# Earlier input and weight prefetch across phase boundaries, a new query-tile order in attention, and the staging of the first gated-linear-attention weight units

A Trainium2 kernel in raw Bass, reviewed for correctness before it was run.

## The reference

~~~python
import math
import jax, jax.numpy as jnp
from jax import lax
import numpy as np
D_MODEL = 1024
BATCH = 1
SEQ = 1024
DEPTH = 1
DEC_BATCH = 8
DEC_SEQ = 1
PAST_LEN = 2048
PAGE_SIZE = 128
MIX_WIDTH = D_MODEL
H_GLA = 4
DV_GLA = MIX_WIDTH // 2 // H_GLA
DK_GLA = DV_GLA // 2
GK_RANK = 16
GK_NORMALIZER = 16.0
GLA_CHUNK = 64
H_DIFF = 4
DV_DIFF = MIX_WIDTH // 2 // H_DIFF
DH_DIFF = DV_DIFF // 2
Q_BLOCK = 128
D_FF = 4 * D_MODEL
EPS = 1e-6
GLA_QK_W = H_GLA * DK_GLA
GLA_V_W = H_GLA * DV_GLA
DIFF_QK_W = H_DIFF * 2 * DH_DIFF
DIFF_V_W = H_DIFF * DV_DIFF
D_IN = 2 * GLA_QK_W + 2 * GLA_V_W + GK_RANK + 2 * DIFF_QK_W + DIFF_V_W
kernel_name = "hybrid_gla_diffattn_decode_step"
def _split_points():
    sizes = [GLA_QK_W, GLA_QK_W, GLA_V_W, GLA_V_W, GK_RANK, DIFF_QK_W, DIFF_QK_W, DIFF_V_W]
    return [int(s) for s in np.cumsum(sizes)[:-1]]
def rmsnorm(x, g):
    xf = x.astype(jnp.float32)
    r = lax.rsqrt(jnp.mean(xf * xf, axis=-1, keepdims=True) + EPS)
    return (xf * r).astype(x.dtype) * g
def gla_block(S, q, k, v, log_a):
    f32 = jnp.float32
    q = q.astype(f32); k = k.astype(f32); v = v.astype(f32)
    b = jnp.cumsum(log_a.astype(f32), axis=1)
    C = q.shape[1]
    causal = jnp.tril(jnp.ones((C, C), dtype=bool))
    expo = b[:, :, None] - b[:, None, :]
    decay = jnp.exp(jnp.where(causal[None, :, :, None, None], expo, -jnp.inf))
    attn = jnp.einsum('bthk,bshk,btshk->bhts', q, k, decay)
    o_intra = jnp.einsum('bhts,bshv->bthv', attn, v)
    o_inter = jnp.einsum('bthk,bhkv->bthv', q * jnp.exp(b), S)
    b_last = b[:, -1]
    k_dec = k * jnp.exp(b_last[:, None] - b)
    S_new = S * jnp.exp(b_last)[..., None] + jnp.einsum('bshk,bshv->bhkv', k_dec, v)
    return S_new, o_intra + o_inter
def gla_prompt(q, k, v, log_a):
    B, T = q.shape[:2]
    n = T // GLA_CHUNK
    def to_blocks(a):
        return a.reshape(B, n, GLA_CHUNK, *a.shape[2:]).swapaxes(0, 1)
    S0 = jnp.zeros((B, H_GLA, DK_GLA, DV_GLA), jnp.float32)
    S, o = lax.scan(lambda s, xs: gla_block(s, *xs), S0,
                    (to_blocks(q), to_blocks(k), to_blocks(v), to_blocks(log_a)))
    return S, o.swapaxes(0, 1).reshape(B, T, H_GLA, DV_GLA)
def diff_attn_prompt(q, k, v, lam):
    B, T = q.shape[:2]
    nb = T // Q_BLOCK
    scale = DH_DIFF ** -0.5
    qb = q.reshape(B, nb, Q_BLOCK, H_DIFF, 2, DH_DIFF).swapaxes(0, 1)
    kpos = jnp.arange(T)
    def one_block(args):
        i, qi = args
        s = jnp.einsum('bqhcd,bkhcd->bhcqk', qi, k).astype(jnp.float32) * scale
        qpos = i * Q_BLOCK + jnp.arange(Q_BLOCK)
        mask = kpos[None, :] <= qpos[:, None]
        p = jax.nn.softmax(jnp.where(mask, s, -jnp.inf), axis=-1)
        a = p[:, :, 0] - lam * p[:, :, 1]
        return jnp.einsum('bhqk,bkhv->bqhv', a.astype(v.dtype), v)
    o = lax.map(one_block, (jnp.arange(nb), qb))
    return o.swapaxes(0, 1).reshape(B, T, H_DIFF, DV_DIFF)
def diff_attn_sample(q, k_new, v_new, k_past, v_past, lam):
    Tn = q.shape[1]
    P = k_past.shape[1]
    scale = DH_DIFF ** -0.5
    s_past = jnp.einsum('bqhcd,bkhcd->bhcqk', q, k_past).astype(jnp.float32) * scale
    s_new = jnp.einsum('bqhcd,bkhcd->bhcqk', q, k_new).astype(jnp.float32) * scale
    causal = jnp.tril(jnp.ones((Tn, Tn), dtype=bool))
    s = jnp.concatenate([s_past, jnp.where(causal, s_new, -jnp.inf)], axis=-1)
    p = jax.nn.softmax(s, axis=-1)
    a = (p[:, :, 0] - lam * p[:, :, 1]).astype(v_new.dtype)
    return (jnp.einsum('bhqk,bkhv->bqhv', a[..., :P], v_past)
            + jnp.einsum('bhqk,bkhv->bqhv', a[..., P:], v_new))
def hybrid_layer(x, p, gla_fn, attn_fn, lambda_init):
    B, T, _ = x.shape
    h = rmsnorm(x, p['norm_mix_g'])
    z = jnp.einsum('btd,de->bte', h, p['w_in'])
    gq, gk, gv, gg, glr, dq, dk, dv = jnp.split(z, _split_points(), axis=-1)
    q_g = gq.reshape(B, T, H_GLA, DK_GLA) * (DK_GLA ** -0.5)
    k_g = gk.reshape(B, T, H_GLA, DK_GLA)
    v_g = gv.reshape(B, T, H_GLA, DV_GLA)
    gate_logit = jnp.einsum('btr,rk->btk', glr, p['w_gk2']) + p['b_gk']
    log_a = (jax.nn.log_sigmoid(gate_logit.astype(jnp.float32)) / GK_NORMALIZER).reshape(B, T, H_GLA, DK_GLA)
    S_new, o_g = gla_fn(q_g, k_g, v_g, log_a)
    o_g = rmsnorm(o_g.astype(x.dtype), p['gla_norm_g']) * jax.nn.silu(gg.reshape(B, T, H_GLA, DV_GLA))
    q_d = rmsnorm(dq.reshape(B, T, H_DIFF, 2, DH_DIFF), p['q_norm_g'])
    k_d = rmsnorm(dk.reshape(B, T, H_DIFF, 2, DH_DIFF), p['k_norm_g'])
    v_d = dv.reshape(B, T, H_DIFF, DV_DIFF)
    lam = (jnp.exp(jnp.sum((p['lambda_q1'] * p['lambda_k1']).astype(jnp.float32)))
           - jnp.exp(jnp.sum((p['lambda_q2'] * p['lambda_k2']).astype(jnp.float32)))
           + lambda_init)
    o_d = attn_fn(q_d, k_d, v_d, lam)
    o_d = rmsnorm(o_d, p['diff_norm_g']) * (1.0 - lambda_init)
    mix = jnp.concatenate([o_g.reshape(B, T, -1), o_d.reshape(B, T, -1).astype(o_g.dtype)], axis=-1)
    x = x + jnp.einsum('bte,ed->btd', mix, p['w_out'])
    h2 = rmsnorm(x, p['norm_ffn_g'])
    u = jnp.square(jax.nn.relu(jnp.einsum('btd,df->btf', h2, p['w_up'])))
    x = x + jnp.einsum('btf,fd->btd', u, p['w_down'])
    return x, k_d, v_d, S_new
def setup_inputs(seed: int = 0) -> dict:
    key = jax.random.key(seed)
    ks = jax.random.split(key, 24)
    f32 = jnp.float32
    n_pages = PAST_LEN // PAGE_SIZE
    n_pool = (DEC_BATCH * n_pages * 5) // 4
    nrm = lambda k, shape, s: jax.random.normal(k, shape, f32) * s
    gain = lambda k, n: 1.0 + 0.02 * jax.random.normal(k, (DEPTH, n), f32)
    page_table = jax.random.permutation(ks[5], n_pool)[: DEC_BATCH * n_pages]
    page_table = page_table.reshape(DEC_BATCH, n_pages).astype(jnp.int32)
    return {
        'x_prompt': nrm(ks[0], (BATCH, SEQ, D_MODEL), 1.0),
        'x_sample': nrm(ks[1], (DEC_BATCH, DEC_SEQ, D_MODEL), 1.0),
        'cache_k': nrm(ks[2], (DEPTH, n_pool, PAGE_SIZE, H_DIFF, 2, DH_DIFF), 1.0),
        'cache_v': nrm(ks[3], (DEPTH, n_pool, PAGE_SIZE, H_DIFF, DV_DIFF), 1.0),
        'page_table': page_table,
        'state_gla': nrm(ks[4], (DEPTH, DEC_BATCH, H_GLA, DK_GLA, DV_GLA), 0.5),
        'norm_mix_g': gain(ks[6], D_MODEL),
        'w_in': nrm(ks[7], (DEPTH, D_MODEL, D_IN), D_MODEL ** -0.5),
        'w_gk2': nrm(ks[8], (DEPTH, GK_RANK, GLA_QK_W), GK_RANK ** -0.5),
        'b_gk': nrm(ks[9], (DEPTH, GLA_QK_W), 0.01),
        'gla_norm_g': gain(ks[10], DV_GLA),
        'q_norm_g': gain(ks[11], DH_DIFF),
        'k_norm_g': gain(ks[12], DH_DIFF),
        'lambda_q1': nrm(ks[13], (DEPTH, DH_DIFF), 0.1),
        'lambda_k1': nrm(ks[14], (DEPTH, DH_DIFF), 0.1),
        'lambda_q2': nrm(ks[15], (DEPTH, DH_DIFF), 0.1),
        'lambda_k2': nrm(ks[16], (DEPTH, DH_DIFF), 0.1),
        'diff_norm_g': gain(ks[17], DV_DIFF),
        'w_out': nrm(ks[18], (DEPTH, MIX_WIDTH, D_MODEL), MIX_WIDTH ** -0.5),
        'norm_ffn_g': gain(ks[19], D_MODEL),
        'w_up': nrm(ks[20], (DEPTH, D_MODEL, D_FF), D_MODEL ** -0.5),
        'w_down': nrm(ks[21], (DEPTH, D_FF, D_MODEL), D_FF ** -0.5),
    }
def reference(x_prompt, x_sample, cache_k, cache_v, page_table, state_gla,
              norm_mix_g, w_in, w_gk2, b_gk, gla_norm_g, q_norm_g, k_norm_g,
              lambda_q1, lambda_k1, lambda_q2, lambda_k2, diff_norm_g, w_out,
              norm_ffn_g, w_up, w_down):
    Bd = x_sample.shape[0]
    past = page_table.shape[1] * PAGE_SIZE
    yp, ys = x_prompt, x_sample
    kp_l, vp_l, sp_l, ks_l, vs_l, ss_l = [], [], [], [], [], []
    for l in range(DEPTH):
        lambda_init = 0.8 - 0.6 * math.exp(-0.3 * l)
        p = {
            'norm_mix_g': norm_mix_g[l], 'w_in': w_in[l], 'w_gk2': w_gk2[l], 'b_gk': b_gk[l],
            'gla_norm_g': gla_norm_g[l], 'q_norm_g': q_norm_g[l], 'k_norm_g': k_norm_g[l],
            'lambda_q1': lambda_q1[l], 'lambda_k1': lambda_k1[l],
            'lambda_q2': lambda_q2[l], 'lambda_k2': lambda_k2[l],
            'diff_norm_g': diff_norm_g[l], 'w_out': w_out[l], 'norm_ffn_g': norm_ffn_g[l],
            'w_up': w_up[l], 'w_down': w_down[l],
        }
        yp, kp, vp, sp = hybrid_layer(yp, p, gla_prompt, diff_attn_prompt, lambda_init)
        k_past = cache_k[l, page_table].reshape(Bd, past, H_DIFF, 2, DH_DIFF)
        v_past = cache_v[l, page_table].reshape(Bd, past, H_DIFF, DV_DIFF)
        s0 = state_gla[l].astype(jnp.float32)
        gla_fn = lambda q, k, v, a, s0=s0: gla_block(s0, q, k, v, a)
        attn_fn = lambda q, k, v, lam, kp_=k_past, vp_=v_past: diff_attn_sample(q, k, v, kp_, vp_, lam)
        ys, ksm, vsm, ssm = hybrid_layer(ys, p, gla_fn, attn_fn, lambda_init)
        kp_l.append(kp); vp_l.append(vp); sp_l.append(sp)
        ks_l.append(ksm); vs_l.append(vsm); ss_l.append(ssm)
    k_prompt = jnp.stack(kp_l); v_prompt = jnp.stack(vp_l); gla_state_prompt = jnp.stack(sp_l)
    k_sample = jnp.stack(ks_l); v_sample = jnp.stack(vs_l); gla_state_sample = jnp.stack(ss_l)
    return (yp, ys, k_prompt, v_prompt, gla_state_prompt, k_sample, v_sample, gla_state_sample)
_drawn_inputs = setup_inputs
def setup_inputs(seed=0):
    import zlib
    import numpy as np
    out = dict(_drawn_inputs(seed))
    spreads = {}
    factors = {'b_gk': 8.0,
     'gla_norm_g': 6.487,
     'q_norm_g': 5.331,
     'k_norm_g': 3.123,
     'lambda_k1': 3.062,
     'lambda_k2': 2.758,
     'diff_norm_g': 5.766,
     'norm_ffn_g': 3.479}
    for name, (base, spread) in spreads.items():
        noise = np.random.default_rng([zlib.crc32(name.encode()), seed]).standard_normal(out[name].shape)
        drawn = base * np.exp(spread * noise) if base else spread * noise
        out[name] = __import__('jax').numpy.asarray(drawn.astype(out[name].dtype))
    for name, factor in factors.items():
        out[name] = (out[name] * factor).astype(out[name].dtype)
    return out
~~~

## The kernel before

This version passed the check below.

Parts that the change does not touch are left out, as marked.

~~~python
import math
from contextlib import ExitStack
import numpy as np
import concourse.bass as bass
from concourse import mybir
FP32 = mybir.dt.float32
FP32R = mybir.dt.float32r
I32 = mybir.dt.int32
ALU = mybir.AluOpType
ACT = mybir.ActivationFunctionType
X = mybir.AxisListType.X
P = 128
D_MODEL = 1024
KT = D_MODEL // P
SEQ = 1024
NS = 8
NT = SEQ + NS
NTILE = SEQ // P
NBLK = 3
BLK = NT // NBLK
EPS = 1e-6
H = 4
DH = 64
DV = 128
W = H * DV
PAGES = 16
PAGE = 128
NPOOL = 160
D_FF = 4096
LAMBDA_INIT = 0.8 - 0.6 * math.exp(-0.3 * 0)
GK_NORMALIZER = 16.0
RAW = 3
SLAB = 256
NEG = -1e30
RESERVED = 16512
ARENA = 207.75
# ... lines 37 to 51 left out
        self.eng.wait_ge(self.sem, n if self.extra is None else self.extra + n)
    def enter(self, it, per):
        self.extra, self.per, self.start = it * per, per, self.n
    def leave(self, iterations):
        assert self.n - self.start == self.per, (self.n - self.start, self.per)
        self.n, self.extra = self.start + iterations * self.per, None
def split_matmuls(pe, out, lhs, rhs, n=KT):
    for k in range(n):
        (lh, ll), (rh, rl) = lhs(k), rhs(k)
        pe.matmul(out, lh, rh, start=k == 0, stop=False)
        pe.matmul(out, lh, rl, start=False, stop=False)
        last = pe.matmul(out, ll, rh, start=False, stop=k == n - 1)
    return last
def setup(nc, a, m, sem):
    with nc.Block(no_gpsimd_drain=True) as block:
        loaded, made, done = sem("const_loaded"), sem("const_made"), sem("const_done")
        @block.sync
        def _(sp):
            sp.dma_start(m["gcol"][:, :], a["norm_cols"]).then_inc(loaded, 16)
            sp.dma_start(m["bgk"][:, :], a["b_gk_cols"]).then_inc(loaded, 16)
            sp.dma_start(m["gains"][:, :], a["vectors"].partition_broadcast(P)).then_inc(loaded, 16)
            sp.dma_start(m["pages"][:, :], a["page_table"]).then_inc(loaded, 16)
            sp.dma_start(m["wgk"][:, :], a["w_gk2"]).then_inc(loaded, 16)
            sp.wait_ge(loaded, 80)
        @block.gpsimd
        def _(pool):
            st = Steps(pool, made)
            st.note(pool.memset(m["ident"][:, :], 0.0))
            st.note(pool.memset(m["ones"][:, :], 1.0))
            st.note(pool.memset(m["half"][:, :], -0.5))
            st.note(pool.memset(m["eps_dv"][:, :], DV * EPS))
            st.note(pool.memset(m["cbias"][:, :], 0.0))
            st.wait()
            st.then(pool.affine_select(out=m["ident"][:, :], in_=m["ident"][:, :], compare_op=ALU.not_equal,
                                       fill=1.0, base=0, pattern=[[-1, P]], channel_multiplier=1))
            st.note(pool.affine_select(out=m["cbias"][:, :], in_=m["cbias"][:, :], compare_op=ALU.is_ge,
                                       fill=NEG, base=0, pattern=[[-1, P]], channel_multiplier=1))
            st.wait()
        @block.vector
        def _(dve):
            st = Steps(dve, done)
            dve.wait_ge(loaded, 80)
            g = m["gains"]
            st.note(dve.tensor_scalar(m["gcol"][:, :], m["gcol"][:, :], math.sqrt(D_MODEL), None, ALU.mult))
            st.note(dve.tensor_scalar(g[:, 64:128], g[:, 64:128], math.sqrt(DH), None, ALU.mult))
            st.note(dve.tensor_scalar(g[:, 384:512], g[:, 384:512], math.sqrt(DV), None, ALU.mult))
# ... lines 98 to 109 left out
def rms_columns(blk, xt, sq, m, ps, s):
# ... lines 111 to 122 left out
    def dve_eps(dve):
        dve.wait_ge(s("summed"), blk + 1)
        dve.tensor_scalar(x, ps[:, 6, 0:BLK], D_MODEL * EPS, None, ALU.add).then_inc(s("eps"), 1)
    def act_rsqrt(act):
        act.wait_ge(s("eps"), blk + 1)
# ... lines 128 to 143 left out
    def act_high(act, j):
        act.wait_ge(s("scaled"), 2 * blk + j + 1)
        k = slice(j * half, (j + 1) * half)
        act.activation(m["xh"][:, k, cols], sq[:, k, :], ACT.Copy).then_inc(s("high"), 1)
    def dve_low(dve, j):
        dve.wait_ge(s("high"), 2 * blk + j + 1)
        k = slice(j * half, (j + 1) * half)
        dve.tensor_tensor(m["xl"][:, k, cols], sq[:, k, :], m["xh"][:, k, cols].bitcast(FP32),
                          ALU.subtract).then_inc(s("low"), 1)
    return act_square, pe_sum, dve_eps, act_rsqrt, dve_scale, act_high, dve_low
class Named:
    def __init__(self, sem, prefix, gain):
        self.sem, self.prefix, self.gain = sem, prefix, gain
    def __call__(self, what):
        return self.sem(f"{self.prefix}_{what}")
def project_diff(nc, a, m, ps, sem, at):
    NU = 12
    xt = at("xt0", 23.75, [P, KT, NT])
    sq = at("sq0", 56, [P, KT, BLK])
    xin = at("xin", 84, [P, 2, D_MODEL])
    raw = at("raw1", 156.5, [P, RAW, 1024])
    wh = at("wh1", 168.5, [P, 4, 1024], FP32R)
    wl = at("wl1", 184.5, [P, 4, 1024], FP32R)
    tq = at("tq", 200.5, [P, 2, SLAB])
    t1 = at("t1", 202.5, [P, 2, SLAB])
    m["rs"] = [at("rs1_x", 205, [P, BLK]), at("rs1_y", 9.75, [P, BLK]), at("rs1_t", 11.125, [P, BLK])]
    sums = at("sums", 204.5, [P, 4, 4])
    norm = [rms_columns(b, xt, sq, m, ps, Named(sem, "n1", 0)) for b in range(NBLK)]
    x_in = [sem(f"x_in{i}") for i in range(2)]
    raw_in = [sem(f"raw1_in{i}") for i in range(RAW)]
    turned, xt_made, xt_stored = sem("x_turned"), sem("xt_made"), sem("xt_stored")
    w_high, w_low, slab_used = sem("w1_high"), sem("w1_low"), sem("slab1_used")
    tile_ready, bank_free = sem("tile1_ready"), sem("bank1_free")
    squared, summed, rooted = sem("z_squared"), sem("z_summed"), sem("z_rooted")
    v_copied, qk_made = sem("v_copied"), sem("qk_made")
    stored = sem("kv_stored")
    BANKS = 6
    whv = wh[:, :, :].rearrange("p (s u) (k c) -> p s (u k) c", s=2, c=SLAB)
    wlv = wl[:, :, :].rearrange("p (s u) (k c) -> p s (u k) c", s=2, c=SLAB)
    def tile_of(g):
        if g < 18:
            return g // 6 * 3 + g % 3, g % 6 // 3
        return g % 9, g // 9 % 2
    def units_at(g):
        return {15: [4], 16: [5]}.get(g, [2 * (g // 9) + 2 + (g % 9) // 4] if g >= 18 and g % 9 in (1, 4) and g < 45
                                  else [])
    with nc.Block(no_gpsimd_drain=True) as block:
        @block.sync
        def _(sp):
            def weights(u):
                if u >= RAW:
                    sp.wait_ge(w_low, u - RAW + 1)
                sp.dma_start(raw[:, u % RAW, :], a["w_in_units"][u]).then_inc(raw_in[u % RAW], 16)
            def tokens(t):
                if t >= 2:
                    sp.wait_ge(turned, t - 1)
                if t == 0:
                    sp.dma_start(xin[0:NS, 0, :], a["x_sample"]).then_inc(x_in[0], 16)
                else:
                    sp.dma_start(xin[:, t % 2, :], a["x_prompt"][(t - 1) * P:t * P, :]).then_inc(x_in[t % 2], 16)
            for t in range(NTILE + 1):
                tokens(t)
                if 4 <= t < 4 + RAW:
                    weights(t - 4)
            for u in range(RAW, NU):
                weights(u)
                if u == RAW:
                    sp.wait_ge(xt_made, NTILE + 1)
                    sp.dma_start(a["xt_scratch"], xt[:, :, :].rearrange("p k n -> p (k n)")).then_inc(xt_stored, 16)
            sp.wait_ge(xt_stored, 16)
            sp.wait_ge(qk_made, 36)
            sp.dma_start(a["k_prompt"].rearrange("(t p) n -> p t n", p=P), m["dk"][:, :, :]).then_inc(stored, 16)
            sp.dma_start(a["k_sample"], m["zs"][:, 1, :]).then_inc(stored, 16)
            sp.wait_ge(v_copied, 18)
            sp.dma_start(a["v_prompt"].rearrange("(t p) n -> p t n", p=P), m["dv"][:, :, :]).then_inc(stored, 16)
            sp.dma_start(a["v_sample"], m["zs"][:, 2, :]).then_inc(stored, 16)
        @block.tensor
        def _(pe):
            def turn(t):
                pe.wait_ge(x_in[t % 2], 16 * (t // 2 + 1))
                if t >= 2:
                    pe.wait_ge(xt_made, t - 1)
                rows = NS if t == 0 else P
                for k in range(KT):
                    b = 2 * (t % 2) + k // 4
                    last = pe.transpose(ps[:, b, (k % 4) * P:(k % 4) * P + rows], xin[0:rows, t % 2, k * P:(k + 1) * P],
                                        m["ident"][0:rows, 0:rows])
                last.then_inc(turned, 1)
            def section(i, first):
                for g in range(18):
# ... lines 234 to 236 left out
                    if first:
                        pe.wait_ge(w_low, 2 * s + 2)
                        pe.wait_ge(sem("n1_low"), 2 * blocks_needed(t))
                    elif t == 0:
                        pe.wait_ge(w_low, i * 4 + 2 * s + 2)
                    pe.wait_ge(bank_free, i * 18 + g + 1)
                    c = slice(sample_col(t), sample_col(t) + P)
# ... lines 244 to 249 left out
            for t in range(5, NTILE + 1):
                turn(t)
            pe.wait_ge(xt_made, NTILE + 1)
            section(0, True)
            with pe.Fori(1, 3) as i:
                section(i, False)
        def split_high(act, u):
            act.wait_ge(raw_in[u % RAW], 16 * (u // RAW + 1))
            if u >= 4:
                act.wait_ge(tile_ready, 15 if u < 6 else 9 * (u // 2 - 1))
            act.activation(wh[:, u % 4, :], raw[:, u % RAW, :], ACT.Copy).then_inc(w_high, 1)
        def split_low(dve, u):
            dve.wait_ge(w_high, u + 1)
            dve.tensor_tensor(wl[:, u % 4, :], raw[:, u % RAW, :], wh[:, u % 4, :].bitcast(FP32),
                              ALU.subtract).then_inc(w_low, 1)
        @block.scalar
        def _(act):
            def copy_turned(t):
                act.wait_ge(turned, t + 1)
                n = NS if t == 0 else P
                b = 2 * (t % 2)
                src = ps[:, b:b + 2, :].rearrange("p b (k c) -> p (b k) c", c=P)[:, :, 0:n]
                c = sample_col(t)
                act.activation(xt[:, :, c:c + n], src, ACT.Copy).then_inc(xt_made, 1)
            def square(g):
                act.wait_ge(tile_ready, g + 1)
# ... lines 276 to 292 left out
            copy_turned(8)
            act.wait_ge(xt_made, NTILE + 1)
            norm[1][0](act)
            split_high(act, 2)
# ... lines 297 to 314 left out
            for g in range(36, 54):
# ... lines 316 to 321 left out
                rows = NS if t == 0 else P
                act.activation(dst, ps[0:rows, g % BANKS, 0:SLAB], ACT.Copy).then_inc(v_copied, 1)
        @block.gpsimd
        def _(pool):
# ... lines 326 to 333 left out
        def _(dve):
# ... lines 335 to 386 left out
            for g in range(36, 54):
                for u in units_at(g - 1):
                    split_low(dve, u)
                dve.wait_ge(v_copied, g - 35)
                dve.sem_inc(bank_free, 1)
# ... lines 392 to 398 left out
    for j in range(2):
        page = sp.value_load(m["pages"][0:1, bass.ds(first + j, 1)], min_val=0, max_val=NPOOL - 1)
        sp.dma_start(slot[:, j, :], cache[bass.ds(page, 1), :, :].rearrange("a p n -> p (a n)")).then_inc(arrived, 16)
def attend(nc, a, m, ps, sem, at):
    qpad = at("qpad", 83.75, [P, 2, SEQ])
    kt = at("kt", 156.5, [P, SEQ])
    qst = at("qst", 160.5, [P, NTILE, P])
    kst = at("kst", 164.5, [P, NTILE, P])
    prob = at("prob", 168.5, [P, 2, 2, SEQ])
    attn_t = at("attn_t", 184.5, [P, 2, SEQ])
    qb = at("qb", 192.5, [P, 2, W])
    qm = at("qm", 196.5, [NS, W])
    o = at("o2", 198.5, [P, 4, P])
    osq = at("osq", 200.5, [P, P])
    stat = at("stat", 201, [P, 4, 8])
    oss = at("oss", 201.25, [P, 4])
    kring = [at(f"kr{i}", (55.75, 59.75, 63.75, 5.75)[i], [P, 2, W]) for i in range(4)]
    m["kring"] = kring
    BODY = 16
    ORDER = (1, 3, 5, 7, 6, 4, 2, 0)
    scored, exped = sem("scored"), sem("exped")
    b6_ready, b6_free, b7_ready, b7_free = sem("b6_ready"), sem("b6_free"), sem("b7_ready"), sem("b7_free")
    staged, maxed, mixed, o_rooted, o_written = (sem(x) for x in ("staged", "maxed", "mixed", "o_rooted", "o_written"))
    o_copied = sem("o_copied")
    q_masked, k_multiplied, k_used = sem("q_masked"), sem("k_multiplied"), sem("k_used")
    k_in = [sem(f"k_in{i}") for i in range(4)]
    def tile(n):
        return ORDER[n % 8]
    def lots(i):
        return -(-(i + 1) // 4)
    def order6():
        seq = []
        for n in range(BODY):
            if n % 8 == 0:
                seq += [("q", n, 0), ("k", n, 0)]
            if n >= 2:
                seq += [("a", n - 2, j) for j in range(lots(tile(n - 2)))]
        return seq + [("a", n, j) for n in (BODY - 2, BODY - 1) for j in range(lots(tile(n)))]
    def order7():
        seq = []
        for n in range(BODY):
            if n % 8 == 0:
                seq += [("q", n, 1), ("k", n, 1), ("s", n, 0)]
            if n >= 2:
                seq += [("o", n - 2, 0)]
        return seq + [("o", BODY - 2, 0), ("o", BODY - 1, 0)]
    at6 = {x: i for i, x in enumerate(order6())}
    at7 = {x: i for i, x in enumerate(order7())}
    N6, N7 = len(at6), len(at7)
    def slot_before(g):
        slot = g % 3
        before = g - 3 if g >= 3 else max(x for x in range(2 * BODY) if x % 3 == slot) - 2 * BODY
        return slot, before
    with nc.Block(no_gpsimd_drain=True) as block:
        @block.sync
        def _(sp):
            page_loads(sp, nc, a, m, sem, "cache_k", kring, k_used, k_in, 0, 36, 0)
        @block.tensor
        def _(pe):
            with pe.Fori(0, 2) as it:
                def use6(key):
                    pe.wait_ge(b6_free, it * N6 + at6[key] + 1)
                def use7(key):
                    pe.wait_ge(b7_free, it * N7 + at7[key] + 1)
                def prepare(n):
                    pe.wait_ge(staged, it * 2 + n // 8 + 1)
                    for what, src in (("q", qst), ("k", kst)):
                        for b in range(2):
                            (use6 if b == 0 else use7)((what, n, b))
                            for t in range(4):
                                last = pe.transpose(ps[:, 6 + b, t * P:(t + 1) * P], src[:, 4 * b + t, :],
                                                    m["ident"][:, :])
                            last.then_inc(b6_ready if b == 0 else b7_ready, 1)
                    use7(("s", n, 0))
                    pe.wait_ge(q_masked, it * 2 + n // 8 + 1)
                    pe.matmul(ps[:, 7, :], m["ones"][0:NS, :], qm[:, :], start=True, stop=True).then_inc(b7_ready, 1)
# ... lines 475 to 521 left out
        def _(act):
# ... lines 523 to 525 left out
            with act.Fori(0, 2) as it:
                def prepare(n):
                    for what in ("q", "k"):
                        for b in range(2):
# ... lines 530 to 533 left out
                            if what == "q":
                                act.activation(qpad[0:DH, 0, cols], ps[0:DH, 6 + b, :], ACT.Copy)
                                act.activation(qpad[DH:P, 1, cols], ps[DH:P, 6 + b, :], ACT.Copy).then_inc(free, 1)
                            else:
                                act.activation(kt[:, cols], ps[:, 6 + b, :], ACT.Copy).then_inc(free, 1)
                    act.wait_ge(b7_ready, it * N7 + at7[("s", n, 0)] + 1)
                    act.wait_ge(k_multiplied, it * BODY + n + 1)
                    act.activation(qb[:, n // 8, :], ps[:, 7, :], ACT.Copy).then_inc(b7_free, 1)
                def exponential(n, c):
                    i = tile(n)
# ... lines 544 to 669 left out
def project_gla(nc, a, m, ps, sem, at):
    raw = at("raw2", 156.5, [P, RAW, 1024])
    wh = at("wh2", 168.5, [P, 4, 1024], FP32R)
    wl = at("wl2", 184.5, [P, 4, 1024], FP32R)
    qb = at("qb3", 200.5, [P, 2, W])
    qm = at("qm3", 204.5, [NS, W])
# ... lines 676 to 681 left out
    m["gv"], m["gg"] = gv, gg
    BANKS = 6
    NU = 13
    G_NAT, G_T = 3, 3 + 36
    raw_in = [sem(f"raw2_in{i}") for i in range(RAW)]
    w_high, w_low = sem("w2_high"), sem("w2_low")
    ready, bank_free, copied = sem("group2_ready"), sem("bank2_free"), sem("group2_copied")
    whv = wh[:, :, :].rearrange("p (s u) (k c) -> p s (u k) c", s=2, c=SLAB)
    wlv = wl[:, :, :].rearrange("p (s u) (k c) -> p s (u k) c", s=2, c=SLAB)
    whu = wh[:, :, :].rearrange("p u (k c) -> p u k c", c=P)
    wlu = wl[:, :, :].rearrange("p u (k c) -> p u k c", c=P)
    k_multiplied, k_used, q_masked = sem("k_multiplied"), sem("k_used"), sem("q_masked3")
    k_in = [sem(f"k_in{i}") for i in range(4)]
    q_spread, q_copied = sem("q_spread"), sem("q_copied")
    logit, logit_free = sem("logit"), sem("logit_free")
    gate_clamped, gate_exp, gate_made, gate_gained = (sem(x) for x in ("gate_clamped", "gate_exp", "gate_made",
                                                                       "gate_gained"))
    beside = list(range(2, 18)) + list(range(20, 36, 4)) + list(range(36, 48))
    def hi_slot(r):
        return 3 if r == 0 else (r - 1) % 4
    def split_high(act, r):
        act.wait_ge(raw_in[r % RAW], 16 * (r // RAW + 1))
        if r == 4:
            act.wait_ge(ready, 3)
        if r >= 5:
            act.wait_ge(ready, G_NAT + 9 * ((r - 1) // 2 - 1))
        act.activation(wh[:, hi_slot(r), :], raw[:, r % RAW, :], ACT.Copy).then_inc(w_high, 1)
    def split_low(dve, r):
        dve.wait_ge(w_high, r + 1)
        dve.tensor_tensor(wl[:, hi_slot(r), :], raw[:, r % RAW, :], wh[:, hi_slot(r), :].bitcast(FP32),
                          ALU.subtract).then_inc(w_low, 1)
    def units_after(g):
        j = g // 9 + 1
        return {1: [1 + 2 * j], 4: [2 + 2 * j]}.get(g % 9, [])
    with nc.Block(no_gpsimd_drain=True) as block:
        @block.sync
        def _(sp):
            def weights(r):
                if r >= RAW:
                    sp.wait_ge(w_low, r - RAW + 1)
                src = a["w_low_unit"] if r == 0 else a["w_in_units"][12 + r - 1]
                sp.dma_start(raw[:, r % RAW, :], src).then_inc(raw_in[r % RAW], 16)
            def free_at(r):
                q = r - RAW
                return -1 if q < 3 else 9 * ((q - 1) // 2 - 1) + (1, 4)[(q - 1) % 2]
            r = 0
            for v in range(4, 33):
                while r < NU and (v == 32 or free_at(r) <= beside[v - 4]):
                    weights(r)
                    r += 1
                    if r == 2:
                        sp.dma_start(a["od_scratch"].rearrange("(t p) n -> p t n", p=P), m["dq"][:, :, :])\
                            .then_inc(sem("od_stored"), 16)
                if v < 32:
                    sp.wait_ge(k_used, 32 + v + 1)
                    load_unit(sp, a["cache_k"], m, kring[v % 4], k_in[v % 4], 64 + 2 * v)
        @block.gpsimd
        def _(pool):
            def multiply(v):
                pool.wait_ge(q_copied, v // 8 + 1)
# ... lines 742 to 763 left out
        def _(pe):
            pe.wait_ge(w_low, 1)
            for k in range(NBLK):
                c = slice(k * BLK, (k + 1) * BLK)
# ... lines 768 to 779 left out
            def slab(i, s, hooks=()):
                pe.wait_ge(w_low, i * 4 + 2 * s + 3)
                for t in range(NTILE + 1):
                    g = s * 9 + t
# ... lines 784 to 797 left out
            for s in range(2):
                pe.wait_ge(w_low, 11 + 2 * s)
                for mt in range(2):
                    for k in range(NBLK):
# ... lines 802 to 809 left out
        def _(act):
# ... lines 811 to 815 left out
            for k in range(NBLK):
                act.wait_ge(ready, k + 1)
                act.activation(low[:, k * BLK:(k + 1) * BLK], ps[0:16, k, 0:BLK], ACT.Copy).then_inc(copied, 1)
            def copy_query(x):
                act.wait_ge(q_spread, x + 1)
                if x >= 2:
                    act.wait_ge(k_multiplied, 40 + 8 * (x - 1))
                act.activation(qb[:, x % 2, :], ps[:, 7, :], ACT.Copy).then_inc(q_copied, 1)
            copy_query(0)
            soft = sem("softplus")
            for g in range(36):
# ... lines 827 to 840 left out
                if g < 18:
                    act.wait_ge(ready, G_NAT + g + 1)
                    dst = zs[:, 3, cols] if t == 0 else gv[:, t - 1, cols]
                    act.activation(dst, ps[0:rows, bank, 0:SLAB], ACT.Copy).then_inc(copied, 1)
                else:
                    act.wait_ge(gate_clamped, g - 17)
                    act.activation(sg[g % 2][0:rows, :], sg[g % 2][0:rows, :], ACT.Exp).then_inc(gate_exp, 1)
            act.wait_ge(sem("b_made"), 17)
            for n in range(12):
# ... lines 850 to 853 left out
                dst = (gq, gk)[s][:, mt, k * BLK:(k + 1) * BLK]
                act.activation(dst, ps[:, (G_T + n) % BANKS, 0:BLK], ACT.Copy, scale=(DH ** -0.5, 1.0)[s])\
                    .then_inc(copied, 1)
        @block.vector
        def _(dve):
            st = Steps(dve, sem("gla_steps"))
            dve.sem_inc(bank_free, BANKS)
            dve.sem_inc(logit_free, 1)
            def mask_query(x):
                if x:
                    dve.wait_ge(q_spread, x)
                dve.tensor_scalar(qm[:, :], zs[:, 0, :], m["ident"][0:NS, 4 + x:5 + x], None, ALU.mult)\
                    .then_inc(q_masked, 1)
            def reduce_keys(v):
                dve.wait_ge(k_multiplied, 40 + v + 1)
                dve.tensor_reduce(m["sd"][:, 4 + v // 8, 2 * (v % 8):2 * (v % 8) + 2, :].rearrange("p g h -> p (g h)"),
                                  kring[v % 4][:, :, :].rearrange("p j (h d) -> p (j h) d", d=DH),
                                  X, ALU.add).then_inc(k_used, 1)
            mask_query(0)
            split_low(dve, 0)
            split_low(dve, 1)
            split_low(dve, 2)
            dve.wait_ge(copied, 3)
            dve.sem_inc(bank_free, 3)
            dve.wait_ge(sem("od_stored"), 16)
            def gate_logit(n):
                mt, k = n // 3, n % 3
                dve.wait_ge(logit, n + 1)
                dve.tensor_scalar(b[:, mt, k * BLK:(k + 1) * BLK], ps[:, 6, 0:BLK], m["bgk"][:, mt:mt + 1], None,
                                  ALU.add).then_inc(logit_free, 1)
            def clamp(g):
                rows = NS if g % 9 == 0 else P
                dve.wait_ge(ready, G_NAT + g + 1)
                if g >= 20:
                    dve.wait_ge(gate_gained, g - 19)
                dve.tensor_scalar(sg[g % 2][0:rows, :], ps[0:rows, (G_NAT + g) % BANKS, 0:SLAB], -1.0, 80.0,
                                  ALU.mult, ALU.min).then_inc(gate_clamped, 1)
            def gate(g):
# ... lines 892 to 899 left out
            for g in range(36):
                for r in units_after(g):
                    split_low(dve, r)
                if 2 <= g < 8:
                    gate_logit(g - 2)
# ... lines 905 to 934 left out
def recur(nc, a, m, ps, sem, at):
# ... lines 936 to 980 left out
    def outer_bank(x):
        return (4 + x) % 8
    def head_norm(dve, st, src, work, sums, times, dst, name):
        hv = lambda v: v.rearrange("p (h d) -> p h d", d=DV)
        st.then(dve.tensor_copy(work, src))
# ... lines 986 to 1002 left out
    UNITS = PAGES // 2
    BY_SP = 5
# ... lines 1005 to 1012 left out
    with nc.Block(no_gpsimd_drain=True) as block:
        state_in, soft_done = sem("state_in"), sem("soft_done")
        @block.sync
        def _(sp):
# ... lines 1017 to 1026 left out
            with sp.Fori(0, NS - 1) as it:
                for v in range(BY_SP):
                    sp.wait_ge(v_used, it * UNITS + (v + 1))
                    load_unit(sp, a["cache_v"], m, vring[v], v_in[v], it * PAGES + (PAGES + 2 * v))
            sp.wait_ge(chunk_scaled, 2 + 2 * NTILE)
            sp.dma_start(a["gla_state_prompt"].rearrange("t p v -> p t v"), s_now[:, :, :])\
                .then_inc(sem("prompt_state_stored"), 16)
# ... lines 1034 to 1073 left out
        def _(act):
# ... lines 1075 to 1085 left out
            def copy_kd(it, u):
                act.wait_ge(kd_turned, nth(it, u, 1, 1))
                act.wait_ge(state_summed, nth(it, u, 1, 1))
                act.activation(kd[:, :], ps[:, 5, 0:2 * P], ACT.Copy).then_inc(kd_made, 1)
            def square(it, u):
                act.wait_ge(o_summed, nth(it, u, 1, 3))
# ... lines 1092 to 1187 left out
        def _(dve):
# ... lines 1189 to 1227 left out
            def pick(it, u, l):
# ... lines 1229 to 1235 left out
                else:
# ... lines 1237 to 1239 left out
                    mask = mask.unsqueeze(1).to_broadcast([P, H, P // (2 * n), n])
                dve.copy_predicated(out, mask, src).then_inc(level_picked, 1)
            def main(it, u, between):
                dve.wait_ge(v_used, nth(it, u, 8, 8))
# ... lines 1244 to 1363 left out
def project_out(nc, a, m, ps, sem, at):
# ... lines 1365 to 1385 left out
    with nc.Block(no_gpsimd_drain=True) as block:
        @block.sync
        def _(sp):
            for u in range(KT):
                if u == 1:
                    sp.wait_ge(sem("prompt_state_stored"), 16)
                    sp.dma_start(od[:, :, :], a["od_scratch"].rearrange("(t p) n -> p t n", p=P)).then_inc(od_in, 16)
                    sp.wait_ge(turned, 2)
                if u >= 3:
                    sp.wait_ge(w_low, u - 2)
                sp.dma_start(raw[u % 3][:, :], a["w_out_units"][u]).then_inc(raw_in[u % 3], 16)
                if u == 2:
                    sp.dma_start(xt[:, :, :].rearrange("p k n -> p (k n)"), a["xt_scratch"]).then_inc(xt_in, 16)
            for x in range(2):
                sp.wait_ge(w_low, KT - 2 + x)
                feed["load_first"](sp, x)
            sp.wait_ge(sem("n2_low"), 2 * NBLK)
            feed["sync"](sp)
        @block.tensor
        def _(pe):
            for j, (t, half) in enumerate(halves):
# ... lines 1407 to 1411 left out
                for k in range(4):
                    f = slice(k * P, (k + 1) * P)
                    src = m["zs"][:, (4, 0)[half], f] if t == 0 else (m["gg"], od)[half][:, t - 1, f]
                    last = pe.transpose(ps[:, 4 + j % 4, k * P:k * P + n], src, m["ident"][0:n, 0:n])
                last.then_inc(turned, 1)
            pe.wait_ge(t_low, len(halves))
            for g in range(NBLK * KT):
                blk, u = divmod(g, KT)
                if blk == 0:
                    pe.wait_ge(w_low, u + 1)
                if g >= 4:
                    pe.wait_ge(added, g - 3)
# ... lines 1424 to 1431 left out
        def _(act):
            def split_high(u):
                act.wait_ge(raw_in[u % 3], 16 * (u // 3 + 1))
                act.activation(wh[u][:, :, :], raw[u % 3][:, :].rearrange("p (k c) -> p k c", c=P), ACT.Copy)\
                    .then_inc(w_high, 1)
            for j in range(len(halves)):
                act.wait_ge(turned, j + 1)
                src, f, c = turned_view(j)
                act.activation(xh[:, f, c], src, ACT.Copy).then_inc(t_high, 1)
            for u in range(KT):
                split_high(u)
# ... lines 1443 to 1453 left out
        def _(dve):
            feed["credits"](dve)
            def split_low(u):
                dve.wait_ge(w_high, u + 1)
                dve.tensor_tensor(wl[u][:, :, :], raw[u % 3][:, :].rearrange("p (k c) -> p k c", c=P),
                                  wh[u][:, :, :].bitcast(FP32), ALU.subtract).then_inc(w_low, 1)
            for j in range(len(halves)):
                dve.wait_ge(t_high, j + 1)
                src, f, c = turned_view(j)
                dve.tensor_tensor(xl[:, f, c], src, xh[:, f, c].bitcast(FP32), ALU.subtract).then_inc(t_low, 1)
            for u in range(3):
                split_low(u)
# ... lines 1466 to 1487 left out
def feed_forward(nc, a, m, ps, sem, at):
    FT = 4
    GROUPS = D_FF // (FT * P)
# ... lines 1491 to 1510 left out
    UP, DOWN = FT * NBLK, NBLK * KT
# ... lines 1512 to 1516 left out
    def sync(sp):
# ... lines 1518 to 1537 left out
        for i in range(4):
            sp.wait_ge(y_stored[i], 16 * len(range(i, NTILE + 1, 4)))
    def tensor(pe):
        def up(g):
# ... lines 1542 to 1560 left out
        def turn(t):
# ... lines 1562 to 1565 left out
            for k in range(KT):
                last = pe.transpose(ps[0:n, 2 * (t % 2) + k // 4, (k % 4) * P:(k % 4 + 1) * P], xt[:, k, c],
                                    m["ident"][:, :])
            last.then_inc(turned, 1)
        with pe.Fori(0, GROUPS - 1) as g:
            up(g)
# ... lines 1572 to 1582 left out
    def scalar(act):
# ... lines 1584 to 1588 left out
        def group(g, last):
            for x in range(FT):
                act.wait_ge(down_in[x % 2], g * (16 * FT // 2) + 16 * (x // 2 + 1))
                act.wait_ge(up_ready, g * UP + (NBLK * x + 1))
                act.activation(dh[:, x, :], raw_down[:, x % 2, :], ACT.Copy).then_inc(down_high, 1)
                for blk in range(NBLK):
                    i = x * NBLK + blk
                    act.wait_ge(up_ready, g * UP + (i + 1))
                    act.activation(u_relu[i % 2][:, :], ps[:, i % 4, 0:BLK], ACT.Relu).then_inc(relu_made, 1)
                    act.wait_ge(u_made, g * UP + (i + 5))
                    act.activation(uh[:, x, cols(blk)], u_full[i % 2][:, :], ACT.Copy).then_inc(u_high, 1)
                if not (last and x >= 2):
                    high_up(g, x + 2)
# ... lines 1602 to 1604 left out
        for t in range(NTILE + 1):
            act.wait_ge(turned, t + 1)
            if t >= 4:
                act.wait_ge(y_stored[t % 4], 16 * (t // 4))
# ... lines 1609 to 1612 left out
    def vector(dve):
        def low_up(g, x):
            dve.wait_ge(up_high, g * FT + (x + 1))
            dve.tensor_tensor(wl[:, x % 2, :, :], raw_up[:, x % 2, :].rearrange("p (k c) -> p k c", c=P),
                              wh[:, x % 2, :, :].bitcast(FP32), ALU.subtract).then_inc(up_split, 1)
        def group(g, last):
            for x in range(FT):
# ... lines 1620 to 1648 left out
    def low_first(dve, x):
        dve.wait_ge(up_high, x + 1)
        dve.tensor_tensor(wl[:, x, :, :], m["raw5"][(KT + x) % 3][:, :].rearrange("p (k c) -> p k c", c=P),
                          wh[:, x, :, :].bitcast(FP32), ALU.subtract).then_inc(up_split, 1)
    def credits(dve):
        dve.sem_inc(u_made, 4)
# ... lines 1655 to 1659 left out
def program(nc, a):
    with ExitStack() as ctx:
        sems = {}
        def sem(name):
            if name not in sems:
                sems[name] = nc.alloc_semaphore(name=name)
# ... lines 1666 to 1672 left out
        ctx.enter_context(nc.sbuf_tensor("arena", [P, int(ARENA * 256)], FP32))
        ps = ctx.enter_context(nc.psum_tensor("ps", [P, 8, 512], FP32))
        m = {
            "ident": at("ident", 0, [P, P]),
            "ones": at("ones", 0.5, [P, P]),
            "cbias": at("cbias", 1, [P, P]),
            "gains": at("gains", 1.5, [P, 640]),
            "gcol": at("gcol", 4, [P, 2 * KT]),
            "bgk": at("bgk", 4.0625, [P, 2]),
            "neglam": at("neglam", 4.09375, [P, 4]),
            "half": at("half", 4.125, [P, 1]),
            "eps_dv": at("eps_dv", 4.15625, [P, 1]),
            "pages": at("pages", 4.25, [1, NS * PAGES], I32),
            "wgk": at("wgk", 4.75, [16, 256]),
            "lmask": at("lmask", 5.75, [P, 8, P]),
            "sd": at("sd", 9.75, [P, NS, PAGES, 8]),
            "zs": at("zs", 13.75, [NS, 5, W]),
            "dk": at("dk", 23.75, [P, NTILE, W]),
            "dv": at("dv", 39.75, [P, NTILE, W]),
            "dq": at("dq", 67.75, [P, NTILE, W]),
            "xh": at("xh", 92, [P, KT, NT], FP32R),
            "xl": at("xl", 124.25, [P, KT, NT], FP32R),
        }
        setup(nc, a, m, sem)
        project_diff(nc, a, m, ps, sem, at)
        attend(nc, a, m, ps, sem, at)
        project_gla(nc, a, m, ps, sem, at)
        clear_semaphores()
        recur(nc, a, m, ps, sem, at)
        project_out(nc, a, m, ps, sem, at)
_OUTS = [("y_prompt", (1, SEQ, D_MODEL), (SEQ, D_MODEL)), ("y_sample", (NS, 1, D_MODEL), (NS, D_MODEL)),
         ("k_prompt", (1, 1, SEQ, H, 2, DH), (SEQ, W)), ("v_prompt", (1, 1, SEQ, H, DV), (SEQ, W)),
         ("gla_state_prompt", (1, 1, H, DH, DV), (2, P, DV)),
         ("k_sample", (1, NS, 1, H, 2, DH), (NS, W)), ("v_sample", (1, NS, 1, H, DV), (NS, W)),
         ("gla_state_sample", (1, NS, H, DH, DV), (NS, 2, P, DV))]
def units(w, cols):
    n = w.shape[1]
    v = w.reshape(KT, P, n // cols, cols).transpose(2, 1, 0, 3)
    return v.reshape(n // cols, P, KT * cols)
def kernel(**inputs):
# ... lines 1713 to 1738 left out
    a = {n: nc.dram_tensor(f"in_{n}", x.shape, I32 if n == "page_table" else FP32, kind="ExternalInput").ap()
         for n, x in laid.items()}
    for n, _, s in _OUTS:
        a[n] = nc.dram_tensor(f"out_{n}", s, FP32, kind="ExternalOutput").ap()
    a["xt_scratch"] = nc.dram_tensor("xt_scratch", (P, KT * NT), FP32, kind="Internal").ap()
    a["od_scratch"] = nc.dram_tensor("od_scratch", (SEQ, W), FP32, kind="Internal").ap()
# ... lines 1745 to 1748 left out
~~~

## The change

The change hides load latency at phase boundaries. The sample tokens and first prompt tile are fetched during constant setup. The small low-rank gate weight unit is fetched at the end of `attend` into its own area `w_first`, so `project_gla` can start splitting weights at once. Since `w_first` leaves slot 0 of the raw ring empty, unit 3 can be loaded there without waiting for unit 0. The query tiles of each head are also visited in a new order of sizes.

~~~diff
--- before.py
+++ after.py
@@ -66,8 +66,10 @@
     with nc.Block(no_gpsimd_drain=True) as block:
         loaded, made, done = sem("const_loaded"), sem("const_made"), sem("const_done")
         @block.sync
         def _(sp):
+            sp.dma_start(m["xin"][0:NS, 0, :], a["x_sample"]).then_inc(sem("x_in0"), 16)
+            sp.dma_start(m["xin"][:, 1, :], a["x_prompt"][0:P, :]).then_inc(sem("x_in1"), 16)
             sp.dma_start(m["gcol"][:, :], a["norm_cols"]).then_inc(loaded, 16)
             sp.dma_start(m["bgk"][:, :], a["b_gk_cols"]).then_inc(loaded, 16)
             sp.dma_start(m["gains"][:, :], a["vectors"].partition_broadcast(P)).then_inc(loaded, 16)
             sp.dma_start(m["pages"][:, :], a["page_table"]).then_inc(loaded, 16)
@@ -159,9 +161,9 @@
 def project_diff(nc, a, m, ps, sem, at):
     NU = 12
     xt = at("xt0", 23.75, [P, KT, NT])
     sq = at("sq0", 56, [P, KT, BLK])
-    xin = at("xin", 84, [P, 2, D_MODEL])
+    xin = m["xin"]
     raw = at("raw1", 156.5, [P, RAW, 1024])
     wh = at("wh1", 168.5, [P, 4, 1024], FP32R)
     wl = at("wl1", 184.5, [P, 4, 1024], FP32R)
     tq = at("tq", 200.5, [P, 2, SLAB])
@@ -194,15 +196,11 @@
                 if u >= RAW:
                     sp.wait_ge(w_low, u - RAW + 1)
                 sp.dma_start(raw[:, u % RAW, :], a["w_in_units"][u]).then_inc(raw_in[u % RAW], 16)
             def tokens(t):
-                if t >= 2:
-                    sp.wait_ge(turned, t - 1)
-                if t == 0:
-                    sp.dma_start(xin[0:NS, 0, :], a["x_sample"]).then_inc(x_in[0], 16)
-                else:
-                    sp.dma_start(xin[:, t % 2, :], a["x_prompt"][(t - 1) * P:t * P, :]).then_inc(x_in[t % 2], 16)
-            for t in range(NTILE + 1):
+                sp.wait_ge(turned, t - 1)
+                sp.dma_start(xin[:, t % 2, :], a["x_prompt"][(t - 1) * P:t * P, :]).then_inc(x_in[t % 2], 16)
+            for t in range(2, NTILE + 1):
                 tokens(t)
                 if 4 <= t < 4 + RAW:
                     weights(t - 4)
             for u in range(RAW, NU):
@@ -413,10 +411,11 @@
     stat = at("stat", 201, [P, 4, 8])
     oss = at("oss", 201.25, [P, 4])
     kring = [at(f"kr{i}", (55.75, 59.75, 63.75, 5.75)[i], [P, 2, W]) for i in range(4)]
     m["kring"] = kring
+    m["w_first"] = at("w_first", 202.75, [P, 1024])
     BODY = 16
-    ORDER = (1, 3, 5, 7, 6, 4, 2, 0)
+    ORDER = (1, 2, 4, 6, 7, 5, 3, 0)
     scored, exped = sem("scored"), sem("exped")
     b6_ready, b6_free, b7_ready, b7_free = sem("b6_ready"), sem("b6_free"), sem("b7_ready"), sem("b7_free")
     staged, maxed, mixed, o_rooted, o_written = (sem(x) for x in ("staged", "maxed", "mixed", "o_rooted", "o_written"))
     o_copied = sem("o_copied")
@@ -452,8 +451,9 @@
     with nc.Block(no_gpsimd_drain=True) as block:
         @block.sync
         def _(sp):
             page_loads(sp, nc, a, m, sem, "cache_k", kring, k_used, k_in, 0, 36, 0)
+            sp.dma_start(m["w_first"][:, :], a["w_low_unit"]).then_inc(sem("raw2_in0"), 16)
         @block.tensor
         def _(pe):
             with pe.Fori(0, 2) as it:
                 def use6(key):
@@ -696,32 +696,34 @@
     logit, logit_free = sem("logit"), sem("logit_free")
     gate_clamped, gate_exp, gate_made, gate_gained = (sem(x) for x in ("gate_clamped", "gate_exp", "gate_made",
                                                                        "gate_gained"))
     beside = list(range(2, 18)) + list(range(20, 36, 4)) + list(range(36, 48))
+    def raw_unit(r):
+        return m["w_first"][:, :] if r == 0 else raw[:, r % RAW, :]
     def hi_slot(r):
         return 3 if r == 0 else (r - 1) % 4
     def split_high(act, r):
         act.wait_ge(raw_in[r % RAW], 16 * (r // RAW + 1))
         if r == 4:
             act.wait_ge(ready, 3)
         if r >= 5:
             act.wait_ge(ready, G_NAT + 9 * ((r - 1) // 2 - 1))
-        act.activation(wh[:, hi_slot(r), :], raw[:, r % RAW, :], ACT.Copy).then_inc(w_high, 1)
+        act.activation(wh[:, hi_slot(r), :], raw_unit(r), ACT.Copy).then_inc(w_high, 1)
     def split_low(dve, r):
         dve.wait_ge(w_high, r + 1)
-        dve.tensor_tensor(wl[:, hi_slot(r), :], raw[:, r % RAW, :], wh[:, hi_slot(r), :].bitcast(FP32),
+        dve.tensor_tensor(wl[:, hi_slot(r), :], raw_unit(r), wh[:, hi_slot(r), :].bitcast(FP32),
                           ALU.subtract).then_inc(w_low, 1)
     def units_after(g):
         j = g // 9 + 1
         return {1: [1 + 2 * j], 4: [2 + 2 * j]}.get(g % 9, [])
     with nc.Block(no_gpsimd_drain=True) as block:
         @block.sync
         def _(sp):
             def weights(r):
-                if r >= RAW:
+                if r > RAW:
                     sp.wait_ge(w_low, r - RAW + 1)
-                src = a["w_low_unit"] if r == 0 else a["w_in_units"][12 + r - 1]
-                sp.dma_start(raw[:, r % RAW, :], src).then_inc(raw_in[r % RAW], 16)
+                if r:
+                    sp.dma_start(raw[:, r % RAW, :], a["w_in_units"][12 + r - 1]).then_inc(raw_in[r % RAW], 16)
             def free_at(r):
                 q = r - RAW
                 return -1 if q < 3 else 9 * ((q - 1) // 2 - 1) + (1, 4)[(q - 1) % 2]
             r = 0
@@ -868,10 +870,11 @@
                 dve.wait_ge(k_multiplied, 40 + v + 1)
                 dve.tensor_reduce(m["sd"][:, 4 + v // 8, 2 * (v % 8):2 * (v % 8) + 2, :].rearrange("p g h -> p (g h)"),
                                   kring[v % 4][:, :, :].rearrange("p j (h d) -> p (j h) d", d=DH),
                                   X, ALU.add).then_inc(k_used, 1)
+            split_low(dve, 0)
+            dve.wait_ge(w_low, 1)
             mask_query(0)
-            split_low(dve, 0)
             split_low(dve, 1)
             split_low(dve, 2)
             dve.wait_ge(copied, 3)
             dve.sem_inc(bank_free, 3)
@@ -1688,8 +1691,9 @@
             "sd": at("sd", 9.75, [P, NS, PAGES, 8]),
             "zs": at("zs", 13.75, [NS, 5, W]),
             "dk": at("dk", 23.75, [P, NTILE, W]),
             "dv": at("dv", 39.75, [P, NTILE, W]),
+            "xin": at("xin", 84, [P, 2, D_MODEL]),
             "dq": at("dq", 67.75, [P, NTILE, W]),
             "xh": at("xh", 92, [P, KT, NT], FP32R),
             "xl": at("xl", 124.25, [P, KT, NT], FP32R),
         }
~~~

## The check

The check is the build for the chip, then a run in the instruction-level simulator with its race detector on. The run must end, and the outputs must be finite and agree with the reference within bounds. The ways it can end:

A. it passes
B. a data race: two accesses to the same memory (SBUF, PSUM or DRAM) that nothing orders, a PSUM bank conflict among them
C. a semaphore race: a wait that different increments can meet, or an increment or clear that is not ordered with a wait and can change what the wait sees
D. deadlock or hang: instructions wait on each other for ever, whether the build finds the cycle, the simulator stops, or the run times out
E. NaN or inf turns up in an output or on the way
F. wrong values: finite, but they differ from the reference by more than the check allows
G. a read of memory that was never written or still holds another tile's data, or an access out of bounds
H. the build refuses the kernel: no space, an operand or instruction that the hardware rules do not allow, or a check of the builder such as low-precision accumulation
I. the chip stops the program with an error

## The review, before the run

**Token prefetch.** `xin` stays at 84–92 KiB, clear of `dq` (67.75–83.75) and `xh` (from 92), and nothing visible in `setup` touches it. `sem("x_in0")` and `sem("x_in1")` are the semaphores that `project_diff` names. Tiles 0 and 1 bring each to 16. Tile 2 is issued after `sp.wait_ge(turned, t - 1)`, so PE has already consumed the first 16 of `x_in0`. Tile 3 does the same for `x_in1`. Counts are unchanged. Safe.

**Tile order.** `lots` gives 1,1,2,2,2,2,1,1 for both the old and new `ORDER`. So `order6`, `order7`, `N6`, `N7` and every bank count are the same. `slot_before` does not use the tile number. The first and last tiles are still 1 and 0. All eight tiles are visited once per head. Safe as far as the visible code shows.

**Memory of `w_first`, 202.75–206.75.** In `attend` the visible allocations near it end with `oss` at 201.25, so the area is free. It was `t1`, `sums` and `rs1_x` in `project_diff`, which is a block earlier. SP issues the load after its 36 page units, which wait on `k_used`.

In `project_gla` the area overlaps, of the visible allocations, most of `qb3[:, 1]` (202.5–204.5) and all of `qm3` (204.5–206.5). The first `qm` write is now behind `split_low(dve, 0)` and `dve.wait_ge(w_low, 1)`. That split itself waited for `w_high` 1, so both readers of `w_first` are finished. `copy_query(1)` waits for `q_spread` 2, which follows `q_masked` and therefore `w_low` 1. `copy_query(0)` writes 200.5–202.5, outside the area. Safe.

**Raw ring memory.** Unit 0 no longer occupies `raw[:, 0, :]`, so writing unit 3 there needs no earlier reader to finish. The former user is `kt`, closed off by the block boundary. The bytes are safe.

**Semaphore `raw2_in0`: least trust.** Two transfers now increment it early:
- `w_first`, 16, issued at the end of `attend`, with no wait for its completion on SP;
- unit 3, 16, through `.then_inc(raw_in[r % RAW], 16)` with 3 % 3 = 0.

In `project_gla`, `free_at(r)` is −1 for r = 0 to 5, so at v = 4 the SP walks straight through. `weights(0)` issues nothing. `weights(1)`, the `od_scratch` store and `weights(2)` have no wait. `weights(3)` used to stop at `sp.wait_ge(w_low, 1)`; `if r > RAW:` now skips that. The first stop is `weights(4)`, on `w_low` 2.

ACT's unit 0 wait is `act.wait_ge(raw_in[r % RAW], 16 * (r // RAW + 1))`, which is `raw2_in0 >= 16`. The old `w_low` wait proved that ACT had passed this before unit 3 was issued. Nothing proves it now. An attend boundary between the two issues does not help: other stores (`stored`) cross a block boundary in flight, and `setup` waits explicitly for its own constants.

So 16 can be made of some completions from `w_first` and some from unit 3. The Trainium skill's DMA page says a transfer posts its increments from up to 16 independent engines. It also says that two transfers in flight on one semaphore can satisfy a wait before the first has landed. Issue order on one queue does not close this. Then `split_high(act, 0)` could read an unfinished `w_first`.

The other visible rings keep one semaphore per slot and reissue only after the consumer's wait. This place breaks that pattern. The final counts (16, 32, 48, 64, 80) are right, so there is no hang, and a usual run would give right values. The race detector should object to the wait.

**Progress.** `split_low(0)` ahead of `mask_query(0)` needs only `w_high` 1, which needs only `w_first`. No cycle.

**Numerics, shapes, build.** `w_first` is `[P, 1024]`, equal to a raw slot. Arithmetic is unchanged.

Chances: A 20%, B 7%, C 66%, D 2%, E 1%, F 2%, G 1%, H 1%, I 0%.
Forecast: C.

## The result

The version failed with a semaphore race.

~~~text
SemaphoreRace: SP (I-4337) increments semaphore 153:raw2_in0 from 16 to 32 and is not ordered after Activation (I-6660)'s wait for it >= 16, which can be met by SP (I-2309) (incremented it to 16) and also by this update: on hardware the wait may pass after either.
~~~

## The repair

A later version passed the same check. Against the failing version:

~~~diff
--- before.py
+++ after.py
@@ -713,19 +713,19 @@
         dve.tensor_tensor(wl[:, hi_slot(r), :], raw_unit(r), wh[:, hi_slot(r), :].bitcast(FP32),
                           ALU.subtract).then_inc(w_low, 1)
     def units_after(g):
         j = g // 9 + 1
         return {1: [1 + 2 * j], 4: [2 + 2 * j]}.get(g % 9, [])
     with nc.Block(no_gpsimd_drain=True) as block:
         @block.sync
         def _(sp):
             def weights(r):
-                if r > RAW:
+                if r >= RAW:
                     sp.wait_ge(w_low, r - RAW + 1)
                 if r:
                     sp.dma_start(raw[:, r % RAW, :], a["w_in_units"][12 + r - 1]).then_inc(raw_in[r % RAW], 16)
             def free_at(r):
                 q = r - RAW
                 return -1 if q < 3 else 9 * ((q - 1) // 2 - 1) + (1, 4)[(q - 1) % 2]
             r = 0
             for v in range(4, 33):
                 while r < NU and (v == 32 or free_at(r) <= beside[v - 4]):
~~~

## Why

**The fault.** Two transfers raise one semaphore, `raw2_in0`, and nothing orders the second after the wait meant for the first.

The first transfer is the new load at the end of `attend`: `sp.dma_start(m["w_first"][:, :], a["w_low_unit"]).then_inc(sem("raw2_in0"), 16)`. It takes the count from 0 to 16.

The second is in `project_gla`, through `.then_inc(raw_in[r % RAW], 16)`. `RAW` is 3, and `if r:` makes `r = 0` issue nothing. The first unit there with `r % RAW == 0` is therefore `r = 3`, which takes the count from 16 to 32.

The only wait for 16 in the printed code is ACT's `act.wait_ge(raw_in[r % RAW], 16 * (r // RAW + 1))` with `r = 0`. For `r = 3` the same line asks for 32. So in the tool's message I-2309 is the `w_first` load, I-4337 is the load of unit 3, and I-6660 is ACT's wait for unit 0.

**The order of events.** `free_at(r)` is -1 for `r` up to 5, and `beside[0]` is 2. At `v = 4` SP therefore runs through `weights(0)` to `weights(3)` before it reaches the first `k_used` wait. `weights(1)` and `weights(2)` contain no wait.

Before the change, `weights(3)` stopped at `sp.wait_ge(w_low, 1)`. With `if r > RAW:` it does not, and the first stop is `weights(4)`, on `w_low` 2. SP can thus issue unit 3 before ACT has passed its wait for 16. The wait can then be met after either update, which is what the message says.

The removed wait did two jobs. It kept unit 3 from overwriting unit 0 in ring slot 0, and it kept the second increment behind ACT's wait. Moving unit 0 to `w_first` ended the first job and left the second.

**The repair.** The whole repair is `if r > RAW:` back to `if r >= RAW:`. Unit 3 again waits for `w_low` 1. DVE posts that in `split_low(dve, 0)` after `dve.wait_ge(w_high, r + 1)`, and ACT posts `w_high` 1 only after the activation that follows its wait. The increment to 32 therefore comes after the wait for 16. This is a real ordering and not a silenced check.

The wait did not hang in the passing run: `split_low(dve, 0)` is the first split on DVE and needs only ACT's split of unit 0, which waits for the `w_first` load already issued in the earlier block.

**What has nothing to do with it.** The repaired version keeps the `xin` prefetch, the new `ORDER`, the place of `w_first` at 202.75, `raw_unit`, and the move of `split_low(dve, 0)` ahead of `mask_query(0)`. It passes with all of them.

**Not settled.** The failing run ended at this message, so it shows nothing of its output values. A separate semaphore for `w_first` would also remove the shared count and let unit 3 start early, provided the wait values of the later units on `raw2_in0` were lowered to match; not run. Whether waiting on SP for `w_first` to land before issuing unit 3 would satisfy the checker is also not run.

## On a chip

It could do harm: the Trainium skill's page "DMA: Bandwidth & Descriptors" says that when two transfers in flight share one semaphore, completions of the later can fill the count before the earlier has fully landed, so ACT could split a partly stale `w_first`. No chip run is shown. Units 1 and 2 and the `od_scratch` store are issued between the two loads, so how often the timing would allow it is not known.

## The review in hindsight

The review was right, and it named the pair of updates and the wait that the tool later reported. The deciding step was to walk SP through `project_gla` with numbers: `free_at(r)` of -1 means nothing stops SP before `weights(3)`, and `if r > RAW:` removes the only wait there.

It kept two questions apart. The bytes of `raw[:, 0, :]` were judged safe because unit 0 no longer sits there, and that was correct. It then asked what else the old wait had proved, and found that it had also shown ACT to be past its wait for 16.

The same review had just checked the `xin` prefetch, where tile 2 raises `x_in0` a second time. There `sp.wait_ge(turned, t - 1)` stands before the second load, so that reuse was rightly closed.

Its remark that a usual run would give right values is not shown by any run, but the forecast did not depend on it.

## What to carry to other kernels

When a buffer is moved and a wait is dropped because the memory no longer conflicts, check what else the wait ordered. If the reload still increments the same semaphore, something must still keep it from meeting the consumer's wait for the earlier count, as SP's wait for `w_low` 1 does here. Correct final totals do not show this: for each wait, list every increment that could meet it and find what holds the later ones back. A load moved into an earlier phase needs the same check against the next user of its semaphore.
